# A change to a kernel

A Trainium2 kernel in Tile for eight cores. Each change is traced through the code before it is run; then its result is given, and at the end why.

## The inputs

From the reference program:

~~~python
D_MODEL = 2048
BATCH = 1
SEQ = 256
DEPTH = 1
CHUNK = 64
H_A = 8
DK_A = 128
DV_A = 128
D_A = H_A * DK_A
H_B = 8
DH_B = 128
D_B = H_B * DH_B
N_PAST_CHUNKS = 8
BAND = N_PAST_CHUNKS + 1
REL_FUTURE = CHUNK - 1
REL_PAST = 2 * CHUNK - 1
N_REL = REL_FUTURE + REL_PAST + 1
D_FF = -(-8 * D_MODEL // (3 * 256)) * 256
N_IN = 4 * D_A + 3 * D_B + 2 * D_MODEL
EPS = 1e-6
kernel_name = "hybrid_hgrn2_chunkattn_gated_block"
_drawn_inputs = setup_float32
def setup_float32(seed: int = 0) -> dict:
    key = jax.random.key(0)
    ks = jax.random.split(key, 16)
    f32 = jnp.float32
    def nrm(k, shape, scale):
        return jax.random.normal(k, shape, f32) * scale
    return {
        "x": nrm(ks[0], (BATCH, SEQ, D_MODEL), 1.0),
        "w_in": nrm(ks[1], (DEPTH, D_MODEL, N_IN), D_MODEL ** -0.5),
        "b_gate": nrm(ks[2], (DEPTH, 2 * D_MODEL), 0.02),
        "norm_mix": 1.0 + nrm(ks[3], (DEPTH, D_MODEL), 0.02),
        "norm_ffn": 1.0 + nrm(ks[4], (DEPTH, D_MODEL), 0.02),
        "hgrn_lb_logits": nrm(ks[5], (DEPTH + 1, D_A), 0.5),
        "hgrn_out_gain": 1.0 + nrm(ks[6], (DEPTH, D_A), 0.02),
        "q_gain": 1.0 + nrm(ks[7], (DEPTH, DH_B), 0.02),
        "k_gain": 1.0 + nrm(ks[8], (DEPTH, DH_B), 0.02),
        "rel_bias": nrm(ks[9], (DEPTH, H_B, N_REL), 0.1),
        "w_proj_a": nrm(ks[10], (DEPTH, D_A, D_MODEL), D_A ** -0.5),
        "w_proj_b": nrm(ks[11], (DEPTH, D_B, D_MODEL), D_B ** -0.5),
        "w_out": nrm(ks[12], (DEPTH, D_MODEL, D_MODEL), D_MODEL ** -0.5),
        "w_ffn_in": nrm(ks[13], (DEPTH, D_MODEL, 2 * D_FF), D_MODEL ** -0.5),
        "w_ffn_out": nrm(ks[14], (DEPTH, D_FF, D_MODEL), D_FF ** -0.5),
    }
def setup_float32(seed=0):
    import zlib
    import numpy as np
    out = dict(_drawn_inputs(seed))
    spreads = {}
    factors = {'b_gate': 8.0,
     'norm_mix': 5.508,
     'norm_ffn': 16.623,
     'hgrn_lb_logits': 2.881,
     'hgrn_out_gain': 7.943,
     'q_gain': 8.0,
     'k_gain': 8.0,
     'rel_bias': 24.472}
    for name, (base, spread) in spreads.items():
        noise = np.random.default_rng([zlib.crc32(name.encode()), seed]).standard_normal(out[name].shape)
        drawn = base * np.exp(spread * noise) if base else spread * noise
        out[name] = __import__('jax').numpy.asarray(drawn.astype(out[name].dtype))
    for name, factor in factors.items():
        out[name] = (out[name] * factor).astype(out[name].dtype)
    return out
def setup_inputs():
    return {k: jnp.asarray(v).astype(jnp.bfloat16) for k, v in setup_float32(0).items()}
~~~

## The kernel

This version passes the check below.

~~~python
import numpy as np
import ml_dtypes
from concourse import bass, mybir
ACT = mybir.ActivationFunctionType
OP = mybir.AluOpType
BF = mybir.dt.bfloat16
F32 = mybir.dt.float32
I32 = mybir.dt.int32
AX = mybir.AxisListType
GROUPS = [list(range(8))]
EIGHT = ("core_a", "core_b", "hbm")
EPS = 1e-6
D = 2048
KT = 16
FH = 704
DEPTH = 4
SYNC = mybir.DependencyInfo(mybir.DependencyClass.Sync, mybir.DependencyReason.DATA)
LEVELS = (128, 64, 32, 16, 8, 4, 2, 1)
C_ID, C_J, C_MASK, C_BLK = 0, 128, 256, 448
def input_shard_spec():
    return {
        "norm_ffn": (None, EIGHT),
        "hgrn_lb_logits": (None, EIGHT),
        "hgrn_out_gain": (None, EIGHT),
        "rel_bias": (None, EIGHT, None),
        "w_proj_a": (None, None, EIGHT),
        "w_proj_b": (None, None, EIGHT),
        "w_out": (None, None, EIGHT),
        "w_ffn_out": (None, None, EIGHT),
    }
def _constants():
    c = np.zeros((128, 576), np.float32)
    c[:, C_ID : C_ID + 128] = np.eye(128)
    c[:, C_J : C_J + 128] = np.eye(128)[::-1]
    s = (np.arange(128) % 32)[:, None]
    t = np.arange(32)[None, :]
    for j, b in enumerate((16, 8, 4, 2, 1)):
        ok = (s // (2 * b) == t // (2 * b)) & (s % (2 * b) < b) & (t % (2 * b) >= b)
        c[:, C_MASK + 32 * j : C_MASK + 32 * j + 32] = ok
    c[:, C_MASK + 160 : C_MASK + 192] = s == t
    c[:, C_BLK : C_BLK + 128] = (np.arange(128)[:, None] // 32) == (np.arange(128)[None, :] // 32)
    return c.astype(ml_dtypes.bfloat16)
def kernel(tc, ins, outs):
    nc = tc.nc
    V, S, P, T, Q = nc.vector, nc.scalar, nc.gpsimd, nc.tensor, nc.sync
    out = outs[0]
    consts = nc.inline_tensor(_constants(), name="consts_tab")
    relx = nc.dram_tensor("relx", [384], BF)
    with (
        tc.sbuf_pool(name="sb", bufs=1) as sb,
        tc.psum_pool(name="psA", bufs=4) as psA,
        tc.psum_pool(name="psB", bufs=4) as psB,
        tc.manual_schedule(engines={mybir.EngineType.PE, mybir.EngineType.SP, mybir.EngineType.DVE, mybir.EngineType.Activation, mybir.EngineType.Pool}),
    ):
        def bank(pool=psA):
            return pool.tile([128, 512], F32, name="bank", tag="bank")
        def bankb():
            return bank(psB)
        def tl(shape, dt, name, tag=None):
            return sb.tile(shape, dt, name=name, tag=tag or name)
        cst = tl([128, 576], BF, "cst")
        zid = tl([128, 384], BF, "zid")
        ones = tl([128, 1], BF, "ones")
        ident = cst[:, C_ID : C_ID + 128]
        anti = cst[:, C_J : C_J + 128]
        mask = cst[:, C_MASK : C_MASK + 192]
        blk = cst[:, C_BLK : C_BLK + 128]
        w_fq = tl([128, 2, KT, 128], BF, "w_fq", "s_fq")
        w_qk = tl([128, KT, 256], BF, "w_qk", "s_b")
        w_ig = tl([128, KT, 256], BF, "w_ig", "s_ig")
        w_v = tl([128, 1, KT, 128], BF, "w_v")
        w_g = tl([128, KT, 512], BF, "w_g", "s_g")
        w_pa = tl([128, 8, 256], BF, "w_pa")
        w_pb = tl([128, 8, 256], BF, "w_pb")
        w_o = tl([128, KT, 256], BF, "w_o")
        w_fhi = tl([128, KT, 2, 320], BF, "w_fhi")
        w_half = tl([128, KT, 2, 64], BF, "w_half", "s_half")
        w_flo = tl([128, KT, 2, 384], BF, "w_flo")
        x_own = tl([128, 2, 256], BF, "x_own")
        x_sb = tl([128, 2, D], BF, "x_sb", "s_x")
        hT = tl([128, KT, 256], BF, "hT", "s_h")
        rmix = tl([16, 128], BF, "rmix")
        rows = tl([16, 128], BF, "rows")
        gmix = tl([128, 16], F32, "gmix")
        cols = tl([128, 16], F32, "cols")
        onesf = tl([128, 256], F32, "onesf")
        mhalf = tl([128, 4], F32, "mhalf")
        V.memset(rows[:], 0.0)
        V.memset(mhalf[:], -0.5)
        V.memset(onesf[:], 1.0)
        V.memset(ones[:], 1.0)
        V.memset(zid[:], 0.0)
        def rpow(dst, src):
            P.tensor_scalar(dst, src, EPS, None, OP.add)
            P.tensor_tensor(dst, dst, mhalf[:, 0 : src.shape[-1]], OP.pow)
        snd = [tl([128, 8, 2, 128], BF, "snd_qk", "s_y"), tl([128, 8, 2, 128], BF, "snd_ig", "s_yB")]
        for t in snd:
            V.memset(t[:], 0.0)
        order = []
        def load(dst, src, after=None):
            i = Q.dma_start(out=dst, in_=src).ins
            for dep in ([order[-DEPTH].name] if len(order) >= DEPTH else []) + ([after.name] if after else []):
                tc.add_manual_dep(i, dep, SYNC, reason="load order")
            order.append(i)
            return i
        Q.dma_start(out=rmix[:], in_=ins["norm_mix"][0, :].rearrange("(k p) -> k p", p=128))
        Q.dma_start(out=cst[:, 0:128], in_=consts[:, 0:128])
        for h in range(2):
            for c in range(2):
                Q.dma_start(out=x_sb[:, h, 1024 * c : 1024 * c + 1024], in_=ins["x"][0, 128 * h : 128 * h + 128, 1024 * c : 1024 * c + 1024])
        tc.keep_in_program_order(S.preload_act_table_set("exp_and_others"))
        P.dma_start(out=rows[6:8], in_=ins["hgrn_lb_logits"][:, :])
        P.dma_start(out=rows[8:9], in_=ins["q_gain"][:, :])
        P.dma_start(out=rows[9:10], in_=ins["k_gain"][:, :])
        P.dma_start(out=rows[0:2], in_=ins["norm_ffn"][0, :].rearrange("(k p) -> k p", p=128))
        pid_q = nc.sync.partition_id()
        pid_p = nc.gpsimd.partition_id()
        slot_s = (nc.scalar.partition_id() % 4) * 2
        slot_v = (nc.vector.partition_id() % 4) * 2
        from_v = nc.vector.partition_id() // 2
        rel_row = tl([1, 384], BF, "rel_row")
        gain_bc = tl([128, 128], BF, "gain_bc")
        for j in range(2):
            P.dma_start(
                out=rows[2 + 2 * j : 4 + 2 * j],
                in_=ins["b_gate"][0, bass.ds(pid_p * 256 + D * j, 256)].rearrange("(k p) -> k p", p=128),
            )
        P.dma_start(out=rel_row[:, 64:255], in_=ins["rel_bias"][0, :, :])
        P.dma_start(out=cst[:, 128:576], in_=consts[:, 128:576])
        P.dma_start(out=gain_bc[:], in_=ins["hgrn_out_gain"][0, :].partition_broadcast(128))
        wi = ins["w_in"][0].rearrange("(k p) n -> p k n", p=128)
        def load_heads(dst, ty):
            for k in range(0, KT, 4):
                load(dst[:, k : k + 4], wi[:, k : k + 4, bass.ds(pid_q * 128 + 1024 * ty, 128)])
        def load_pair(dst, c0):
            for k in range(0, KT, 4):
                load(dst[:, k : k + 4], wi[:, k : k + 4, bass.ds(pid_q * 256 + c0, 256)])
        load_pair(w_qk, 4096)
        load_heads(w_fq[:, 0], 1)
        load_heads(w_fq[:, 1], 0)
        load_pair(w_ig, 2048)
        load_heads(w_v[:, 0], 6)
        for k in range(0, KT, 4):
            for j in range(2):
                load(
                    w_g[:, k : k + 4, 256 * j : 256 * j + 256],
                    wi[:, k : k + 4, bass.ds(pid_q * 256 + 7168 + D * j, 256)],
                )
        def load_proj():
            for w, nm in ((w_pb, "w_proj_b"), (w_pa, "w_proj_a")):
                for k in range(0, 8, 4):
                    load(w[:, k : k + 4], ins[nm][0].rearrange("(k p) n -> p k n", p=128)[:, k : k + 4])
        def load_out(after):
            for k in range(0, KT, 4):
                load(w_o[:, k : k + 4], ins["w_out"][0].rearrange("(k p) n -> p k n", p=128)[:, k : k + 4], after if k == 0 else None)
        wf = ins["w_ffn_in"][0].rearrange("(k p) n -> p k n", p=128)
        def load_ffn(hi, ks, after):
            t, c0, w = (w_fhi, 384, 320) if hi else (w_flo, 0, 384)
            n = ks.step
            for k in ks:
                for u in range(2):
                    load(t[:, k : k + n, u], wf[:, k : k + n, bass.ds(pid_q * FH + 5632 * u + c0, w)], after)
                    after = None
        load_proj()
        pc = bankb()
        T.matmul(pc[:, 0:16], rmix[:], ident[0:16, 0:16], start=True, stop=True)
        V.tensor_copy(gmix[:], pc[:, 0:16])
        ss = tl([128, 2], F32, "ss")
        rstd = tl([128, 2], F32, "rstd")
        junk = tl([128, D], BF, "junk", "s_E")
        diag = tl([128, 256], F32, "diag")
        R = tl([128, 256], F32, "R")
        hbg = tl([128, 4], F32, "hbg")
        lb = tl([128, 8], F32, "lb")
        qk = tl([128, 1], F32, "qk")
        G = tl([128, 256], BF, "G")
        c1, c2, c4, nc4 = (lb[:, i : i + 1] for i in (2, 3, 4, 5))
        def square(h):
            S.activation(junk[:], x_sb[:, h], ACT.Square, scale=D**-0.5, accum_out=ss[:, h : h + 1])
        for h in range(2):
            if h == 0:
                square(0)
            for g4 in range(4):
                pt = bank()
                for j in range(4):
                    k = 4 * g4 + j
                    T.matmul(pt[:, 128 * j : 128 * j + 128], x_sb[:, h, 128 * k : 128 * k + 128], ident, start=True, stop=True)
                if h == 1 and g4 % 2 == 1:
                    for j in range(4):
                        k = 4 * g4 + j
                        S.activation(hT[:, k, 128 * h : 128 * h + 128], pt[:, 128 * j : 128 * j + 128], ACT.Copy, scale=gmix[:, k : k + 1])
                else:
                    V.tensor_tensor(
                        hT[:, 4 * g4 : 4 * g4 + 4, 128 * h : 128 * h + 128],
                        pt[:].rearrange("p (k t) -> p k t", k=4),
                        gmix[:, 4 * g4 : 4 * g4 + 4].unsqueeze(2).to_broadcast([128, 4, 128]),
                        OP.mult,
                    )
        square(1)
        V.tensor_copy(zid[:, 128:256], ident)
        trow = tl([1, 128], BF, "trow")
        srow = tl([1, 128], BF, "srow")
        V.memset(trow[:], 0.0)
        V.memset(trow[:, 0:64], 1.0)
        V.memset(srow[:], 0.0)
        V.memset(srow[:, 64:128], -1e30)
        rpow(rstd[:], ss[:])
        P.tensor_copy(x_own[:], x_sb[:, :, bass.ds(pid_p * 256, 256)])
        def tables():
            T.matmul(pc[:, 16:32], rows[:], ident[0:16, 0:16], start=True, stop=True)
            V.tensor_copy(cols[:], pc[:, 16:32])
            V.tensor_tensor(lb[:, 0:1], cols[:, 7:8], cols[:, 6:7], OP.subtract)
            S.activation(lb[:, 0:1], lb[:, 0:1], ACT.Exp)
            V.tensor_tensor(qk[:], cols[:, 8:9], cols[:, 9:10], OP.mult)
            V.tensor_scalar(hbg[:], cols[:, 2:6], 0.5, None, OP.mult)
            V.tensor_scalar(lb[:, 0:1], lb[:, 0:1], 1.0, None, OP.add)
            V.tensor_scalar(qk[:], qk[:], 128.0**-0.5, None, OP.mult)
            V.reciprocal(lb[:, 1:2], lb[:, 0:1])
            V.tensor_copy(rel_row[:, 0:64], rel_row[:, 64:65].to_broadcast([1, 64]))
            V.tensor_copy(rel_row[:, 255:384], rel_row[:, 254:255].to_broadcast([1, 129]))
            V.tensor_scalar(lb[:, 2:3], lb[:, 1:2], 0.5, 0.5, OP.mult, OP.add)
            V.tensor_scalar(lb[:, 3:4], lb[:, 1:2], -0.5, 0.5, OP.mult, OP.add)
            V.tensor_scalar(lb[:, 4:5], lb[:, 1:2], -0.25, 0.25, OP.mult, OP.add)
            V.tensor_scalar(lb[:, 5:6], lb[:, 1:2], 0.25, -0.25, OP.mult, OP.add)
            P.dma_start(out=relx[:].rearrange("(o n) -> o n", o=1), in_=rel_row[:])
            P.dma_start(out=G[:], in_=bass.AP(relx, 0, [[1, 128], [1, 256]]))
        def scale_rows():
            pR = bankb()
            for h in range(2):
                w = slice(128 * h, 128 * h + 128)
                T.matmul(pR[:, w], onesf[:, 0:128], diag[:, w], start=True, stop=True)
            S.copy(R[:], pR[:, 0:256])
        xfq = tl([128, 2, 256], F32, "xfq")
        th = tl([128, 2, 256], F32, "th")
        lf = tl([128, 256], F32, "lf")
        b = tl([128, 256], F32, "b")
        k_ = tl([128, 256], BF, "k_")
        q_ = tl([128, 256], BF, "q_")
        d = tl([128, 8, 256], F32, "d", "s_x")
        E_ = tl([128, 8, 256], BF, "E", "s_E")
        qke = tl([128, 16, 256], BF, "qke", "s_qk")
        qe, ke = qke[:, 0:8], qke[:, 8:16]
        natB = tl([128, 2, 256], BF, "natB")
        natI = tl([128, 2, 256], BF, "natI")
        natV = tl([128, 256], BF, "natV")
        def sides(ap, B):
            v = ap.rearrange("p (n w) -> p n w", w=2 * B)
            return v[:, :, 0:B], v[:, :, B : 2 * B]
        def level_diff(ls, p1, p2):
            for l in ls:
                B = LEVELS[l]
                bl, br = sides(b[:], B)
                dl, dr = sides(d[:, l], B)
                mid = bl[:, :, B - 1 : B].to_broadcast([128, 128 // B, B])
                (P if B in p1 else V).tensor_tensor(dl, mid, bl, OP.subtract)
                (P if B in p2 else V).tensor_tensor(dr, br, mid, OP.subtract)
        def level_mult(l0, l1):
            n = l1 - l0
            V.tensor_tensor(ke[:, l0:l1], E_[:, l0:l1], k_[:].unsqueeze(1).to_broadcast([128, n, 256]), OP.mult)
            V.tensor_tensor(qe[:, l0:l1], E_[:, l0:l1], q_[:].unsqueeze(1).to_broadcast([128, n, 256]), OP.mult)
        def project(w):
            p = [bank() for _ in range(2)]
            n = w.shape[-1]
            for k in range(KT):
                for h in range(2):
                    T.matmul(p[h][:, 0:n], hT[:, k, 128 * h : 128 * h + 128], w[:, k], start=k == 0, stop=k == KT - 1)
                if k % 4 == 3 and k < KT - 1:
                    yield
            result["nat"] = p
        def hgrn_front():
            V.tensor_tensor(xfq[:, 0], pfq[0][:, 0:256], R[:], OP.mult)
            S.activation(th[:, 0], xfq[:, 0], ACT.Tanh, scale=0.5)
            S.preload_act_table_set("natural_log_exp_and_others")
            S.activation(lf[:], th[:, 0], ACT.Ln, bias=c1, scale=c2)
            S.preload_act_table_set("exp_and_others")
            V.tensor_scalar(k_[:], th[:, 0], nc4, c4, OP.mult, OP.add)
            V.tensor_tensor_scan(b[:], onesf[:], lf[:], 0.0, OP.mult, OP.add)
            level_diff(range(0, 3), (32,), (32,))
            S.activation(E_[:, 0:3], d[:, 0:3], ACT.Exp)
        def hgrn_front2():
            V.tensor_tensor(xfq[:, 1], pfq[1][:, 0:256], R[:], OP.mult)
            S.activation(th[:, 1], xfq[:, 1], ACT.Tanh, scale=0.5)
            level_diff(range(3, 8), (8, 2), (16, 4))
            V.scalar_tensor_tensor(q_[:], th[:, 1], 1.0, xfq[:, 1], OP.add, OP.mult)
        def hgrn_mid():
            S.activation(E_[:, 3:6], d[:, 3:6], ACT.Exp)
            S.activation(E_[:, 6:8], d[:, 6:8], ACT.Exp)
            for l, B in enumerate(LEVELS[:3]):
                el, er = sides(E_[:, l], B)
                V.tensor_tensor(sides(ke[:, l], B)[0], el, sides(k_[:], B)[0], OP.mult)
                V.tensor_tensor(sides(qe[:, l], B)[1], er, sides(q_[:], B)[1], OP.mult)
            level_mult(3, 6)
            level_mult(6, 8)
        anchors = {}
        result = {}
        def attention():
            s4 = tl([128, 4], F32, "s4")
            r4 = tl([128, 4], F32, "r4")
            jk = tl([128, 128], BF, "jk")
            for c in range(2):
                S.activation(jk[:], natB[:, 0, 128 * c : 128 * c + 128], ACT.Square, scale=128**-0.5, accum_out=s4[:, c : c + 1])
            kk = tl([128, 2, 128], F32, "kk")
            V.scalar_tensor_tensor(kk[:].rearrange("p h c -> p (h c)"), natB[:, 1], 1.0 / 128, natB[:, 1], OP.mult, OP.mult)
            V.reduce_sum(s4[:, 2:4], kk[:], axis=AX.X)
            rpow(r4[:], s4[:])
            yield
            qn = tl([128, 4, 128], BF, "qn")
            pt = bankb()
            for c in (2, 3, 0, 1):
                V.tensor_scalar(qn[:, c], natB[:, c // 2, 128 * (c % 2) : 128 * (c % 2) + 128], r4[:, c : c + 1], None, OP.mult)
                T.matmul(pt[:, 128 * c : 128 * c + 128], qn[:, c], ident, start=True, stop=True)
            qT = tl([128, 256], BF, "qT")
            kT = tl([128, 256], BF, "kT")
            S.copy(kT[:], pt[:, 256:512])
            S.activation(qT[:], pt[:, 0:256], ACT.Copy, scale=qk[:])
            yield
            sc = bankb()
            for h, j in ((0, 0), (1, 0), (1, 1)):
                o = sc[:, 128 * (h + j) : 128 * (h + j) + 128]
                T.matmul(o, G[:, 0:128] if j == h else G[:, 128:256], anti, start=True, stop=False)
                if j == h:
                    T.matmul(o, trow[:], srow[:], start=False, stop=False)
                T.matmul(o, qT[:, 128 * h : 128 * h + 128], kT[:, 128 * j : 128 * j + 128], start=False, stop=True)
            yield
            mx = tl([128, 4], F32, "mx")
            pr = tl([128, 384], BF, "pr")
            ws = [slice(0, 128), slice(128, 384)]
            for h in range(2):
                V.reduce_max(mx[:, h : h + 1], sc[:, ws[h]], axis=AX.X)
                V.tensor_scalar(mx[:, h : h + 1], mx[:, h : h + 1], -1.0, None, OP.mult)
                S.activation(pr[:, ws[h]], sc[:, ws[h]], ACT.Exp, bias=mx[:, h : h + 1], accum_out=mx[:, 2 + h : 3 + h])
            yield
            for h in range(2):
                V.reciprocal(mx[:, 2 + h : 3 + h], mx[:, 2 + h : 3 + h])
                V.tensor_scalar(pr[:, ws[h]], pr[:, ws[h]], mx[:, 2 + h : 3 + h], None, OP.mult)
            pp = bankb()
            for c in range(3):
                T.matmul(pp[:, 128 * c : 128 * c + 128], pr[:, 128 * c : 128 * c + 128], ident, start=True, stop=True)
            pT = tl([128, 384], BF, "pT")
            S.copy(pT[:], pp[:, 0:384])
            yield
            po = bankb()
            T.matmul(po[:, 0:128], natV[:, 0:128], pT[:, 0:128], start=True, stop=True)
            T.matmul(po[:, 128:256], natV[:, 0:128], pT[:, 128:256], start=True, stop=False)
            T.matmul(po[:, 128:256], natV[:, 128:256], pT[:, 256:384], start=False, stop=True)
            ys = tl([128, 256], BF, "ysB")
            anchors["yB"] = S.activation(ys[:], po[:, 0:256], ACT.Copy, scale=0.5).ins
            result["yB"] = ys
        sc_a = bankb()
        V.memset(sc_a[:, 0:256], 0.0)
        def hgrn_scores():
            sc = sc_a
            sd = bankb()
            T.matmul(sd[:, 384:512], ke[:, 0, 0:128], qe[:, 0, 128:256], start=True, stop=True)
            for h in range(2):
                t0 = 128 * h
                T.matmul(sc[0:64, t0 + 64 : t0 + 128], ke[:, 1, t0 : t0 + 64], qe[:, 1, t0 + 64 : t0 + 128], start=True, stop=True)
                for m in range(2):
                    s0 = t0 + 64 * m
                    T.matmul(sc[64 * m : 64 * m + 32, s0 + 32 : s0 + 64], ke[:, 2, s0 : s0 + 32], qe[:, 2, s0 + 32 : s0 + 64], start=True, stop=True)
            for h in range(2):
                for m in range(4):
                    w = slice(128 * h + 32 * m, 128 * h + 32 * m + 32)
                    for j in range(6):
                        kk = ke[:, 3 + j, w] if j < 5 else k_[:, w]
                        qq = qe[:, 3 + j, w] if j < 5 else q_[:, w]
                        c = 192 * h + 32 * j
                        T.matmul(sd[32 * m : 32 * m + 32, c : c + 32], kk, qq, start=True, stop=True)
            xT = tl([128, 128], BF, "xT")
            S.copy(xT[:], sd[:, 384:512])
            yield
            mk = tl([128, 2, 6, 32], F32, "mk")
            V.tensor_tensor(
                mk[:],
                sd[:, 0:384].rearrange("p (h j t) -> p h j t", h=2, j=6),
                mask.rearrange("p (j t) -> p j t", j=6).unsqueeze(1).to_broadcast([128, 2, 6, 32]),
                OP.mult,
            )
            red = tl([128, 2, 32], F32, "red")
            V.reduce_sum(red[:], mk[:].rearrange("p h j t -> p h t j"), axis=AX.X)
            yield
            ex = tl([128, 2, 4, 32], F32, "ex")
            for h in range(2):
                V.tensor_tensor(ex[:, h], red[:, h].unsqueeze(1).to_broadcast([128, 4, 32]), blk.rearrange("p (m t) -> p m t", m=4), OP.mult)
            sT = tl([128, 2, 128], BF, "sT")
            V.tensor_tensor(sT[:], ex[:].rearrange("p h m t -> p h (m t)"), sc[:, 0:256].rearrange("p (h t) -> p h t", h=2), OP.add)
            result["xT"], result["sT"] = xT, sT
        def hgrn_out():
            xT, sT = result["xT"], result["sT"]
            po = bankb()
            T.matmul(po[:, 0:128], sT[:, 0], natI[:, 0, 0:128], start=True, stop=True)
            T.matmul(po[:, 128:256], xT[:], natI[:, 0, 0:128], start=True, stop=False)
            T.matmul(po[:, 128:256], sT[:, 1], natI[:, 0, 128:256], start=False, stop=True)
            so = tl([128, 4], F32, "so")
            jk = tl([128, 128], BF, "jk2")
            ya = tl([128, 2, 128], BF, "ya")
            for h in range(2):
                S.activation(jk[:], po[:, 128 * h : 128 * h + 128], ACT.Square, scale=128**-0.5, accum_out=so[:, h : h + 1])
            rpow(so[:, 2:4], so[:, 0:2])
            yield
            gg = result["gg"]
            py = bankb()
            for h in range(2):
                V.scalar_tensor_tensor(ya[:, h], po[:, 128 * h : 128 * h + 128], so[:, 2 + h : 3 + h], gg[:, h], OP.mult, OP.mult)
                T.matmul(py[:, 128 * h : 128 * h + 128], ya[:, h], ident, start=True, stop=True)
            ys = tl([128, 256], BF, "ysA")
            anchors["yA"] = S.activation(ys[:], py[:, 0:256], ACT.Copy, scale=0.25).ins
            result["yA"] = ys
        def gate_a():
            gg = tl([128, 2, 128], F32, "gg")
            gv = natI[:, 1].rearrange("p (h c) -> p h c", h=2)
            S.activation(gg[:], gv, ACT.Tanh, scale=0.5)
            V.scalar_tensor_tensor(gg[:], gg[:], 1.0, gv, OP.add, OP.mult)
            V.tensor_tensor(gg[:], gg[:], gain_bc[:].unsqueeze(1).to_broadcast([128, 2, 128]), OP.mult)
            result["gg"] = gg
        def gates():
            pg = [bank() for _ in range(4)]
            for k in range(KT):
                for c in range(4):
                    T.matmul(pg[c][:, 0:256], w_g[:, k, 128 * c : 128 * c + 128], hT[:, k], start=k == 0, stop=k == KT - 1)
                if k % 2 == 1 and k < KT - 1:
                    yield
            eg = tl([128, 4, 256], F32, "eg", "s_eg")
            result["eg"] = eg
            for c in range(4):
                xg = tl([128, 256], F32, f"xg{c}", ("xfq", "th")[c % 2])
                V.tensor_tensor(xg[:], pg[c][:, 0:256], R[:], OP.mult)
                S.activation(eg[:, c], xg[:], ACT.Tanh, bias=hbg[:, c : c + 1], scale=0.5)
        def run(gen, n):
            for _ in range(n):
                next(gen, None)
        rcv = [tl([128, 8, 2, 128], BF, "rcv_qk", "s_half"), tl([128, 8, 2, 128], BF, "rcv_ig", "s_eg")]
        pqk, pig, pv = project(w_qk), project(w_ig), project(w_v[:, 0])
        att, scores = attention(), hgrn_scores()
        with tc.collective(replica_groups=GROUPS, shared_outs=[t[:] for t in rcv], sems=2) as cc0:
            sems0 = list(cc0.sems)
            def swap(i, dst):
                p = result["nat"]
                pv = [t[:, 0:256].rearrange("p (a c) -> p a c", a=2) for t in p]
                S.activation(snd[i][:, bass.ds(slot_s, 2), 0], pv[0], ACT.Copy, scale=rstd[:, 0:1])
                V.tensor_scalar(snd[i][:, bass.ds(slot_v, 2), 1], pv[1], rstd[:, 1:2], None, OP.mult)
                inc = cc0.remote_dma_broadcast_einops(rcv[i][:], snd[i][:], remote_sem=sems0[i], rearrange="R p S h f -> S p R h f")
                cc0.wait_inc(sems0[i], inc, acquire=[rcv[i][:]])
            def unpack(i, dst):
                V.tensor_copy(
                    dst[:].rearrange("p (z o) hf -> p z o hf", o=1),
                    rcv[i][:].rearrange("p (z s) h f -> p z s (h f)", z=2)[:, :, bass.ds(from_v, 1)],
                )
            def heads(i, z):
                for k in range(KT):
                    T.matmul(pfq[i][:, 0:256], w_fq[:, i, k], hT[:, k], start=k == 0, stop=k == KT - 1)
                    if z and k == 7:
                        z()
            run(pqk, 4)
            swap(0, natB)
            pfq = [bank() for _ in range(2)]
            for h in range(2):
                V.tensor_scalar(diag[:, 128 * h : 128 * h + 128], ident, rstd[:, h : h + 1], None, OP.mult)
            tables()
            heads(0, scale_rows)
            hgrn_front()
            heads(1, None)
            hgrn_front2()
            unpack(0, natB)
            run(att, 1)
            run(pig, 2)
            run(att, 1)
            run(pig, 2)
            hgrn_mid()
            swap(1, natI)
            run(att, 1)
            run(scores, 1)
            run(att, 1)
            run(scores, 1)
            run(pv, 2)
            run(scores, 1)
            run(att, 1)
            run(pv, 2)
            unpack(1, natI)
        S.activation(natV[:, 0:128], result["nat"][0][:, 0:128], ACT.Copy, scale=rstd[:, 0:1])
        V.tensor_scalar(natV[:, 128:256], result["nat"][1][:, 0:128], rstd[:, 1:2], None, OP.mult)
        yA = tl([128, 8, 256], BF, "yA", "s_y")
        yB = tl([128, 8, 256], BF, "yB", "s_yB")
        mAll = [tl([128, 8, 2, 128], BF, f"mAll{h}", ("s_E", "s_x")[h]) for h in range(2)]
        gAll = tl([128, 8, 2, 256], BF, "gAll", "s_qk")
        sAll = [tl([8, 128], F32, f"sAll{h}") for h in range(2)]
        x1b = [tl([128, 2, 128], BF, f"x1b{h}") for h in range(2)]
        def proj(h):
            w = slice(128 * h, 128 * h + 128)
            pm = bank()
            for i, (wt, y) in enumerate(((w_pa, yA), (w_pb, yB))):
                for c in range(2):
                    o = pm[:, 256 * i + 128 * c : 256 * i + 128 * c + 128]
                    for k in range(8):
                        T.matmul(o, wt[:, k, 128 * c : 128 * c + 128], y[:, k, w], start=k == 0, stop=k == 7)
            m2 = tl([128, 4, 128], F32, f"m2{h}", "m2")
            V.scalar_tensor_tensor(m2[:], result["eg"][:, :, w], 1.0, pm[:].rearrange("p (c t) -> p c t", c=4), OP.add, OP.mult)
            ms = tl([128, 2, 128], BF, f"ms{h}")
            anchors[f"m{h}"] = V.tensor_tensor(ms[:], m2[:, 0:2], m2[:, 2:4], OP.add).ins
            return ms
        w2lo = tl([128, 8, 3, 256], BF, "w2lo", "s_b")
        w2hi = tl([128, 8, 2, 256], BF, "w2hi", "s_fq")
        w2h = tl([128, 4, 256], BF, "w2h", "s_ig")
        shared = [t[:] for t in (yA, yB, *mAll, *sAll)] + [gAll[:, :, :, 0:128], gAll[:, :, :, 128:256]]
        with tc.collective(replica_groups=GROUPS, shared_outs=shared, sems=8) as cc:
            sems = list(cc.sems)
            def gather(dst, src, pat="R p f -> S p R f"):
                sem = sems.pop(0)
                inc = cc.remote_dma_broadcast_einops(dst, src, remote_sem=sem, repeat=pat)
                cc.wait_inc(sem, inc, acquire=[dst])
            PAT3 = "R p c f -> S p R c f"
            ga, out_a = gates(), hgrn_out()
            run(att, 1)
            run(out_a, 1)
            gather(yB[:], result["yB"][:])
            gate_a()
            run(ga, 2)
            run(out_a, 1)
            gather(yA[:], result["yA"][:])
            load_out(None)
            load_ffn(True, range(0, KT, 2), None)
            load_ffn(False, range(0, KT, 4), None)
            run(ga, 6)
            for h in range(2):
                ms = proj(h)
                gather(mAll[h][:], ms[:], PAT3)
            def wout(h):
                px = bank()
                for e in range(2):
                    o = px[:, 128 * e : 128 * e + 128]
                    T.matmul(o, x_own[:, h, 128 * e : 128 * e + 128], ident, start=True, stop=False)
                    for k in range(KT):
                        T.matmul(o, w_o[:, k, 128 * e : 128 * e + 128], mAll[h][:, k // 2, k % 2], start=False, stop=k == KT - 1)
                pv = px[:, 0:256].rearrange("p (c t) -> p c t", c=2)
                gx = tl([128, 2, 128], BF, f"gx{h}")
                V.tensor_scalar(gx[:, 0], pv[:, 0], cols[:, 0:1], None, OP.mult)
                anchors[f"g{h}"] = V.tensor_scalar(gx[:, 1], pv[:, 1], cols[:, 1:2], None, OP.mult).ins
                gather(gAll[:, :, :, 128 * h : 128 * h + 128], gx[:], PAT3)
                sq = tl([128, 2, 128], BF, f"sq{h}", "sq")
                S.activation(sq[:], pv, ACT.Square)
                pq = bankb()
                for e in range(2):
                    T.matmul(pq[0:1, 0:128], ones[:, 0:1], sq[:, e], start=e == 0, stop=e == 1)
                sr = tl([1, 128], F32, f"sr{h}")
                S.copy(sr[:], pq[0:1, 0:128])
                gather(sAll[h][:], sr[:], "R p f -> S (R p) f")
                V.tensor_copy(x1b[h][:], pv)
                return sq
            for h in range(2):
                wout(h)
            w2d = ins["w_ffn_out"][0].rearrange("(r f) n -> r f n", r=8)
            for f in range(2):
                for q in range(0, 8, 4):
                    load(w2hi[:, q : q + 4, f], w2d[q : q + 4, 384 + 128 * f : 512 + 128 * f].rearrange("r p n -> p r n"))
            for q in range(2):
                load(w2h[64 * q : 64 * q + 64], w2d.rearrange("(a z) f n -> z f a n", z=2)[q, 640:704])
            for f in range(3):
                for q in range(0, 8, 4):
                    load(w2lo[:, q : q + 4, f], w2d[q : q + 4, 128 * f : 128 + 128 * f].rearrange("r p n -> p r n"))
        aHi = tl([128, 8, 2, 256], BF, "aHi", "s_h")
        aLo = tl([128, 8, 3, 256], BF, "aLo", "s_g")
        aH = tl([128, 8, 256], BF, "aH", "s_y")
        fAll = [tl([128, 8, n], BF, f"fAll{i}", t) for i, (n, t) in enumerate(((256, "s_x"), (128, "s_yB"), (128, "s_E")))]
        shared2 = [aH[0:64], aHi[:], aLo[:, :, 0:2], aLo[:, :, 2], *[t[:] for t in fAll]]
        with tc.collective(replica_groups=GROUPS, shared_outs=shared2, sems=7) as cc:
            sems = list(cc.sems)
            rb = tl([128, 256], F32, "rb")
            s2 = tl([128, 4], F32, "s2")
            diag2 = tl([128, 256], F32, "diag2", "diag")
            def scale_a():
                pq = bankb()
                for h in range(2):
                    T.matmul(pq[:, h : h + 1], sAll[h][:], onesf[0:8, 0:1], start=True, stop=True)
                V.tensor_scalar(s2[:, 0:2], pq[:, 0:2], 1.0 / D, None, OP.mult)
                rpow(s2[:, 2:4], s2[:, 0:2])
                for h in range(2):
                    V.tensor_scalar(diag2[:, 128 * h : 128 * h + 128], ident, s2[:, 2 + h : 3 + h], None, OP.mult)
            def scale_b():
                pb = bankb()
                T.matmul(pb[:, 0:256], onesf[:, 0:128], diag2[:], start=True, stop=True)
                S.copy(rb[:], pb[:, 0:256])
            def ffn_hi():
                pg = [[bank(), bank()], [bank(), bank()], [bankb(), None]]
                for k in range(0, KT, 2):
                    S.copy(w_half[:, k : k + 2], w_fhi[:, k : k + 2, :, 256:320])
                for k in range(KT):
                    if k == 6:
                        scale_a()
                    if k == 13:
                        scale_b()
                    for j in range(3):
                        for u in range(2):
                            if j < 2:
                                w = w_fhi[:, k, u, 128 * j : 128 * j + 128]
                            elif u == 0:
                                w = w_half[:, k].rearrange("p u c -> p (u c)")
                            else:
                                continue
                            T.matmul(pg[j][u][:, 0:256], w, gAll[:, k // 2, k % 2], start=k == 0, stop=k == KT - 1)
                return pg
            def ffn_lo(j):
                pgu = [bankb(), bankb()] if j % 2 == 0 else [bank(), bank()]
                for u in range(2):
                    for k in range(KT):
                        T.matmul(pgu[u][:, 0:256], w_flo[:, k, u, 128 * j : 128 * j + 128], gAll[:, k // 2, k % 2], start=k == 0, stop=k == KT - 1)
                return pgu
            def glu(dst, gv, uv, n):
                z = tl([128, 256], F32, "z")
                V.tensor_tensor(z[0:n], gv, rb[0:n], OP.mult)
                ez = tl([128, 256], F32, "ez")
                S.activation(ez[0:n], z[0:n], ACT.Tanh, scale=0.5)
                zu = tl([128, 256], F32, "zu")
                V.scalar_tensor_tensor(zu[0:n], uv, 0.5, rb[0:n], OP.mult, OP.mult)
                V.tensor_tensor(zu[0:n], zu[0:n], z[0:n], OP.mult)
                V.scalar_tensor_tensor(dst, ez[0:n], 1.0, zu[0:n], OP.add, OP.mult)
            pg = ffn_hi()
            tH = pg[2][0]
            u5 = tl([64, 256], F32, "u5")
            S.copy(u5[:], tH[64:128, 0:256])
            actH = tl([64, 256], BF, "actH")
            glu(actH[:], tH[0:64, 0:256], u5[:], 64)
            gather(aH[0:64], actH[:])
            actHi = tl([128, 2, 256], BF, "actHi")
            actLo = tl([128, 3, 256], BF, "actLo")
            lo = [ffn_lo(0)]
            for j in range(2):
                glu(actHi[:, j], pg[j][0][:, 0:256], pg[j][1][:, 0:256], 128)
            gather(aHi[:], actHi[:], PAT3)
            for j in range(3):
                if j < 2:
                    lo.append(ffn_lo(j + 1))
                glu(actLo[:, j], lo[j][0][:, 0:256], lo[j][1][:, 0:256], 128)
                if j == 0:
                    V.tensor_copy(aH[64:128, 0:8:2], aH[0:64, 1:8:2])
                if j == 1:
                    gather(aLo[:, :, 0:2], actLo[:, 0:2], PAT3)
            gather(aLo[:, :, 2], actLo[:, 2])
            done = 0
            for h, c0, n in ((0, 0, 256), (1, 0, 128), (1, 128, 128)):
                po = bank()
                cs = slice(c0, c0 + n)
                ts = slice(128 * h, 128 * h + 128)
                for a in range(4):
                    T.matmul(po[:, 0:n], aH[:, 2 * a, ts], w2h[:, a, cs], start=a == 0, stop=False)
                for i in range(2):
                    for r in range(8):
                        T.matmul(po[:, 0:n], aHi[:, r, i, ts], w2hi[:, r, i, cs], start=False, stop=False)
                for j in range(3):
                    for r in range(8):
                        T.matmul(po[:, 0:n], aLo[:, r, j, ts], w2lo[:, r, j, cs], start=False, stop=False)
                for e in range(2):
                    z0 = 128 - 128 * e + c0
                    T.matmul(po[:, 0:n], x1b[h][:, e], zid[:, z0 : z0 + n], start=False, stop=e == 1)
                f = tl([128, n], BF, f"f{done}")
                S.copy(f[:], po[:, 0:n])
                gather(fAll[done][:], f[:])
                Q.dma_start(out=out[0, ts, :].rearrange("p (r c) -> p r c", r=8)[:, :, cs], in_=fAll[done][:])
                done += 1
~~~

## The check

Each version is built for the chip and then run in the instruction-level simulator with its race detector on. The run must end, and the outputs must be finite and agree with the reference within bounds. A version can fail by a data race, a semaphore race, a deadlock, NaN or inf, wrong values, a read of memory that it has not written, or a refusal by the build. The simulator fills memory that was never written with NaN and refuses most reads of bytes that still belong to an earlier tile. Tile gives a tile its slot at its first write; tiles of one tag take their slots in the order in which the code first writes them, while other ready work may be reordered; a deadlock over slots is found when the kernel is built.

## Change 1, to the kernel above

~~~diff
--- before.py
+++ after.py
@@ -204,8 +204,14 @@
         V.memset(trow[:, 0:64], 1.0)
         V.memset(srow[:], 0.0)
         V.memset(srow[:, 64:128], -1e30)
+        V.tensor_copy(rel_row[:, 0:64], rel_row[:, 64:65].to_broadcast([1, 64]))
+        V.tensor_copy(rel_row[:, 255:384], rel_row[:, 254:255].to_broadcast([1, 129]))
         rpow(rstd[:], ss[:])
+        for h in range(2):
+            V.tensor_scalar(diag[:, 128 * h : 128 * h + 128], ident, rstd[:, h : h + 1], None, OP.mult)
+        P.dma_start(out=relx[:].rearrange("(o n) -> o n", o=1), in_=rel_row[:])
         P.tensor_copy(x_own[:], x_sb[:, :, bass.ds(pid_p * 256, 256)])
+        P.dma_start(out=G[:], in_=bass.AP(relx, 0, [[1, 128], [1, 256]]))
         def tables():
             T.matmul(pc[:, 16:32], rows[:], ident[0:16, 0:16], start=True, stop=True)
             V.tensor_copy(cols[:], pc[:, 16:32])
@@ -216,14 +222,10 @@
             V.tensor_scalar(lb[:, 0:1], lb[:, 0:1], 1.0, None, OP.add)
             V.tensor_scalar(qk[:], qk[:], 128.0**-0.5, None, OP.mult)
             V.reciprocal(lb[:, 1:2], lb[:, 0:1])
-            V.tensor_copy(rel_row[:, 0:64], rel_row[:, 64:65].to_broadcast([1, 64]))
-            V.tensor_copy(rel_row[:, 255:384], rel_row[:, 254:255].to_broadcast([1, 129]))
             V.tensor_scalar(lb[:, 2:3], lb[:, 1:2], 0.5, 0.5, OP.mult, OP.add)
             V.tensor_scalar(lb[:, 3:4], lb[:, 1:2], -0.5, 0.5, OP.mult, OP.add)
             V.tensor_scalar(lb[:, 4:5], lb[:, 1:2], -0.25, 0.25, OP.mult, OP.add)
             V.tensor_scalar(lb[:, 5:6], lb[:, 1:2], 0.25, -0.25, OP.mult, OP.add)
-            P.dma_start(out=relx[:].rearrange("(o n) -> o n", o=1), in_=rel_row[:])
-            P.dma_start(out=G[:], in_=bass.AP(relx, 0, [[1, 128], [1, 256]]))
         def scale_rows():
             pR = bankb()
             for h in range(2):
@@ -272,19 +274,20 @@
             S.activation(th[:, 0], xfq[:, 0], ACT.Tanh, scale=0.5)
             S.preload_act_table_set("natural_log_exp_and_others")
             S.activation(lf[:], th[:, 0], ACT.Ln, bias=c1, scale=c2)
-            S.preload_act_table_set("exp_and_others")
             V.tensor_scalar(k_[:], th[:, 0], nc4, c4, OP.mult, OP.add)
+        def hgrn_scan():
             V.tensor_tensor_scan(b[:], onesf[:], lf[:], 0.0, OP.mult, OP.add)
             level_diff(range(0, 3), (32,), (32,))
+            S.preload_act_table_set("exp_and_others")
             S.activation(E_[:, 0:3], d[:, 0:3], ACT.Exp)
-        def hgrn_front2():
             V.tensor_tensor(xfq[:, 1], pfq[1][:, 0:256], R[:], OP.mult)
             S.activation(th[:, 1], xfq[:, 1], ACT.Tanh, scale=0.5)
-            level_diff(range(3, 8), (8, 2), (16, 4))
-            V.scalar_tensor_tensor(q_[:], th[:, 1], 1.0, xfq[:, 1], OP.add, OP.mult)
-        def hgrn_mid():
+        def hgrn_front2():
+            level_diff(range(3, 8), (16, 4), (8, 2))
             S.activation(E_[:, 3:6], d[:, 3:6], ACT.Exp)
             S.activation(E_[:, 6:8], d[:, 6:8], ACT.Exp)
+        def hgrn_mid():
+            V.scalar_tensor_tensor(q_[:], th[:, 1], 1.0, xfq[:, 1], OP.add, OP.mult)
             for l, B in enumerate(LEVELS[:3]):
                 el, er = sides(E_[:, l], B)
                 V.tensor_tensor(sides(ke[:, l], B)[0], el, sides(k_[:], B)[0], OP.mult)
@@ -426,6 +429,10 @@
                 xg = tl([128, 256], F32, f"xg{c}", ("xfq", "th")[c % 2])
                 V.tensor_tensor(xg[:], pg[c][:, 0:256], R[:], OP.mult)
                 S.activation(eg[:, c], xg[:], ACT.Tanh, bias=hbg[:, c : c + 1], scale=0.5)
+        def warm(n):
+            p = bank()
+            for _ in range(n):
+                T.matmul(p[:, 0:384], ident, zid[:], start=True, stop=True)
         def run(gen, n):
             for _ in range(n):
                 next(gen, None)
@@ -449,36 +456,35 @@
             def heads(i, z):
                 for k in range(KT):
                     T.matmul(pfq[i][:, 0:256], w_fq[:, i, k], hT[:, k], start=k == 0, stop=k == KT - 1)
-                    if z and k == 7:
+                    if z and k == 3:
                         z()
             run(pqk, 4)
             swap(0, natB)
             pfq = [bank() for _ in range(2)]
-            for h in range(2):
-                V.tensor_scalar(diag[:, 128 * h : 128 * h + 128], ident, rstd[:, h : h + 1], None, OP.mult)
             tables()
             heads(0, scale_rows)
             hgrn_front()
-            heads(1, None)
-            hgrn_front2()
             unpack(0, natB)
             run(att, 1)
-            run(pig, 2)
+            heads(1, None)
+            hgrn_scan()
+            run(pig, 3)
             run(att, 1)
-            run(pig, 2)
-            hgrn_mid()
+            hgrn_front2()
+            run(pig, 1)
             swap(1, natI)
             run(att, 1)
+            hgrn_mid()
+            run(pv, 4)
             run(scores, 1)
             run(att, 1)
-            run(scores, 1)
-            run(pv, 2)
-            run(scores, 1)
-            run(att, 1)
-            run(pv, 2)
-            unpack(1, natI)
+            run(scores, 2)
         S.activation(natV[:, 0:128], result["nat"][0][:, 0:128], ACT.Copy, scale=rstd[:, 0:1])
         V.tensor_scalar(natV[:, 128:256], result["nat"][1][:, 0:128], rstd[:, 1:2], None, OP.mult)
+        V.tensor_copy(
+            natI[:].rearrange("p (z o) hf -> p z o hf", o=1),
+            rcv[1][:].rearrange("p (z s) h f -> p z s (h f)", z=2)[:, :, bass.ds(from_v, 1)],
+        )
         yA = tl([128, 8, 256], BF, "yA", "s_y")
         yB = tl([128, 8, 256], BF, "yB", "s_yB")
         mAll = [tl([128, 8, 2, 128], BF, f"mAll{h}", ("s_E", "s_x")[h]) for h in range(2)]
@@ -488,7 +494,7 @@
         def proj(h):
             w = slice(128 * h, 128 * h + 128)
             pm = bank()
-            for i, (wt, y) in enumerate(((w_pa, yA), (w_pb, yB))):
+            for i, wt, y in ((1, w_pb, yB), (0, w_pa, yA)):
                 for c in range(2):
                     o = pm[:, 256 * i + 128 * c : 256 * i + 128 * c + 128]
                     for k in range(8):
@@ -510,17 +516,20 @@
                 cc.wait_inc(sem, inc, acquire=[dst])
             PAT3 = "R p c f -> S p R c f"
             ga, out_a = gates(), hgrn_out()
+            run(ga, 1)
             run(att, 1)
             run(out_a, 1)
+            gate_a()
+            run(ga, 1)
+            run(att, 1)
             gather(yB[:], result["yB"][:])
-            gate_a()
-            run(ga, 2)
+            run(ga, 1)
             run(out_a, 1)
             gather(yA[:], result["yA"][:])
             load_out(None)
             load_ffn(True, range(0, KT, 2), None)
             load_ffn(False, range(0, KT, 4), None)
-            run(ga, 6)
+            run(ga, 8)
             for h in range(2):
                 ms = proj(h)
                 gather(mAll[h][:], ms[:], PAT3)
@@ -546,8 +555,10 @@
                 gather(sAll[h][:], sr[:], "R p f -> S (R p) f")
                 V.tensor_copy(x1b[h][:], pv)
                 return sq
+            warm(10)
             for h in range(2):
                 wout(h)
+            warm(16)
             w2d = ins["w_ffn_out"][0].rearrange("(r f) n -> r f n", r=8)
             for f in range(2):
                 for q in range(0, 8, 4):
~~~

### Trace

1. Hunks in order.
- h1: the `rel_row` pads, the `diag` scalings and the `relx` and `G` DMAs move up beside `rpow(rstd[:], ss[:])`.
- h2: `tables()` loses the pads and the DMAs.
- h3: the hgrn functions are recut (`hgrn_scan` is new). `q_` moves to `hgrn_mid`, Pool and Vector swap sides at B=16,8,4,2, and the `exp_and_others` preload moves later.
- h4: new `warm(n)`, one psA bank.
- h5: `scale_rows` at k==3, the run order changes, and the natI unpack moves after the `cc0` block.
- h6: `proj` takes the yB half first.
- h7: `gates`, `att` and `out_a` steps are interleaved anew.
- h8: `warm(10)` and `warm(16)` around `wout`.

2. h1: are all sources written by then? `rel_row[:, 64:255]` comes from a Pool DMA issued before the w_in loads. The Vector pads write 0:64 and 255:384, so all 384 elements exist before `P.dma_start(out=relx...)`. `ident` is in cst columns 0:128, already used by the transposes. `ss` has both columns after `square(1)`, above. `diag` is declared with `R`.

3. h1: can Pool and Vector block each other? Vector order: pads, then `diag`. Pool order: rel_bias DMA (early), rpow, relx DMA, x_own copy, G DMA. The pads need only the early DMA; rpow needs Scalar's `square(1)`; `diag` needs rpow; the relx DMA needs the pads. Every arrow points to something earlier on its queue, so there is no cycle. The Trainium skill says that two DMAs on one queue are not ordered for a read after a write, so G must wait for relx to complete. Both accesses go through the tensor `relx`, and Tile makes semaphores from access history; the copy between them removes no edge. G's last source element is 127+255=382, inside 384.

4. h3: which values move past their readers? `b` is written by the scan, then `level_diff(range(0, 3)...)`, the preload, and Exp into `E_[:, 0:3]`. `xfq[:, 1]` reads `pfq[1]`, and `hgrn_scan()` is called after `heads(1, None)`. `hgrn_front2` then writes d[3:8] and E_[3:8]. `hgrn_mid` writes `q_` from th[1] and xfq[1] ahead of every `qe` product. `xg` tiles reuse tags xfq and th, but they are written at the end of `gates`, far after `q_`.

5. h3 engine swap: for B=16 Pool now does `dl` and Vector `dr`; for B=8 the reverse. Level 3 has B=16, 4→8, 5→4, 6→2, 7→1. Each l still gets both halves, and B=1 stays wholly on Vector. Operands are SBUF F32, so Pool's lack of PSUM access is not met. d takes tag s_x from x_sb; Pool's `x_own` copy and Scalar's squares read x_sb earlier in their queues.

6. h3 tables: Ln runs under `natural_log_exp_and_others`, then `att` step 1 runs Square before the exp set returns. Could Square miss its table? The Trainium skill says a missing function gives garbage, and also that a compiler pass puts a load before each activation needing one. So at worst a load is added. The later Exp and Tanh follow the preload on the Scalar queue, kept in order by `manual_schedule`.

7. Generators, counted. `project` yields at k=3,7,11, so four runs finish it: pqk 4; pig 3+1; pv 4. `swap(1, natI)` follows pig's fourth run, so `result["nat"]` is pig's; pv's fourth run then replaces it, which is what the natV lines read. `attention` has 5 yields, six runs: four in `cc0` (after unpack, pig 3, swap, scores 1) and two in `cc`. The sixth sets `result["yB"]`, and the gather follows. It reads natV, written between the blocks. `hgrn_scores` needs three: 1+2. `hgrn_out` needs two; `gate_a()` sits before the second, which reads `result["gg"]`. `gates` has 7 yields, eight runs: 1+1+1+8=11, and `next(gen, None)` swallows the surplus.

8. psA slots, four. First writes in order: pqk0, pqk1, pfq0, pfq1, pig0, pig1, pv0, pv1, pg0..3, pm0, pm1, warm, px0, px1, warm, then four in `ffn_hi`. pig needs pqk freed by `swap(0)`. pv0 and pv1 need pfq0 and pfq1 freed by the two xfq reads, both earlier on Vector. pg2 and pg3 need pv freed: the natV reads stand before the waiting natI copy on Vector, and `run(ga, 1)` is later on PE. Between `ga`'s first and eighth runs nothing else takes psA, since `att` and `out_a` use `bankb`. pm and warm wait on the xg reads, px1 on pm0's read by `m2`. No circle.

9. psB, four: pc, sc_a (memset), pR, att pt, att sc, sd, pp, out_a po, att po, py. att sc needs a slot: pc is freed by the cols copy. sd takes pR's after `S.copy(R[:]...)`. pp takes sc_a's or pt's slot, both read by then: `run(scores, 2)` ends with the sT add, and kT and qT were copied at `att` step 2. The last four (pp, po, po, py) fit together. The pR matmul at k==3 sits inside pfq0's accumulation but in another bank, so its start flag clears no bits of pfq0.

10. h5: natI after the block. Is rcv[1] still safe there? `cc0.wait_inc(sems0[i], inc, acquire=[rcv[i][:]])` is still inside, so arrival is ordered before any later reader of that tile. `eg` takes s_eg only in the last `gates` run, after the Vector copy. gAll and sAll, shared outputs of `cc`, are likewise read after their block ends, so an acquired tile outlives it. What the exit does with its semaphores is not printed; the wait's place has not changed. First natI readers are `out_a` step 1 and `gate_a`, both later. The `from_v` index and view equal those in `unpack`.

11. Do the peers of `cc` overwrite live data? Targets s_y, s_yB, s_E, s_x and s_qk held snd, E_, d and qke. All E_, d and qke readers finish within `hgrn_scores`, wholly issued inside `cc0` before; the snd buffers are read by the swaps. Nothing moved past `cc`'s entry touches these tags. Gathers number 8, in the old order, against `sems=8`.

12. h6: `o` is still 256*i+128*c, with i=1 for w_pb. Each group closes before the next start, and a start clears bits, not data; `m2` sees the same four columns blocks.

13. h8: `warm` multiplies ident [128,128] by zid [128,384] into 384 F32 columns, 1536 bytes of one 2 KiB bank. zid was memset and its middle filled. Repeated starts overwrite on one queue in issue order; the Trainium skill says matmuls complete in program order. No reader exists, so nothing is altered, and the bank's next tenant waits only for PE. No SBUF tile is added.

14. Weighing: no fault found. The riskiest new access is the natI copy reading rcv[1] outside `cc0`, closed by the `acquire=[rcv[i][:]]` wait inside it. What remains is the unseen exit of the collective and the readerless warm bank. The forecast is a pass.

Verdict before the run: it passes the check (chance of passing: 87 in 100).

### Result

The version passed the check.

## Why change 1 passed

A near version read memory that it had not written, or went out of bounds:

~~~text
concourse.bass_interp.WorkerFailure: Worker process crashed during simulation: 1 (exit code 1), 2 (exit code 1), 3 (exit code 1), 4 (exit code 1), 5 (exit code 1), 6 (exit code 1), 7 (exit code 1)
Worker 1 raised RuntimeError: Attempt to read data for psum tensor bank_339 (id: 14) accessed memory that's potentially conflicting with
- bank_255 (line 56, id: 9)
(The other workers' errors are in this exception's `raised`, and on stderr.)
~~~

From that version to this one:

~~~diff
--- before.py
+++ after.py
@@ -467,6 +467,6 @@
             unpack(0, natB)
             run(att, 1)
+            heads(1, None)
             hgrn_scan()
-            heads(1, None)
             run(pig, 3)
             run(att, 1)
~~~

The change moves `V.tensor_tensor(xfq[:, 1], pfq[1][:, 0:256], R[:], OP.mult)` from `hgrn_front2` into the new `hgrn_scan`. `pfq[1]` has no contents until `heads(1, None)` runs its 16 matmuls into it. This version calls `heads(1, None)` and then `hgrn_scan()`, so the read follows the first write and Tile orders it behind the matmuls. In the kernel before the change, `heads(1, None)` directly before `hgrn_front2()` gave the same protection.

The near version differs only in having `hgrn_scan()` first. Tile takes dependencies in code order and gives a tile its slot at its first write, so there the read has no producer to wait for and the tile owns no bytes yet. The message says that a read of `bank_339` met memory potentially conflicting with `bank_255`. The message names neither variable, but its ids fit: counted in code order over both PSUM pools, `pfq[1]` is the fourteenth bank and the last `pt` of the transposes the ninth, and each is the fourth in a round of psA's four slots. The deciding rule, that a read of bytes still belonging to an earlier tile is refused, comes from the check's text and the message. On a chip (not run) such a read would return whatever that bank held, and `q_` would be computed from it.

The trace in hindsight. Step 4 decided it: it follows `pfq[1]` to its reader and states that "`hgrn_scan()` is called after `heads(1, None)`", the very order in which the near version differs. Step 10 rested on the wait inside the block and left the collective's unprinted exit open; it is settled that the wait binds this core's later reads of the buffers in `acquire=`, so the natI copy outside the block stays ordered. The pass settles, for the simulator, that doubt and the readerless bank of `warm`; step 6's table load stays unprinted.

To carry over. When a kernel's functions are recut and their calls reordered, find for each moved read of a PSUM tile the call that first writes it, and check that this call comes earlier in the code.
